# A change to a kernel

A Trainium2 kernel in Tile for eight cores. Each change is traced through the code before it is run; then its result is given, and at the end why.

## The inputs

From the reference program:

~~~python
D_MODEL = 1024
BATCH = 1
SEQ = 256
DEPTH = 1
GRID_W = 64
RET_HEADS = 4
RET_DK = 64
RET_DV = 64
NAT_HEADS = 4
NAT_DIM = 64
NAT_KH = 8
NAT_KW = 16
HGRN_HEADS = 4
HGRN_DK = 64
HGRN_DV = 64
DIFF_HEADS = 4
DIFF_DQK = 64
DIFF_DV = 128
N_BRANCH = 4
CHUNK = 64
Q_BLOCK = 128
N_EXPERTS = 64
TOP_K = 8
N_GROUPS = 8
TOPK_GROUPS = 4
EXPERT_HIDDEN = 256
SHARED_HIDDEN = 256
ROUTED_SCALE = 2.5
MOE_BLOCK = 128
EPS = 1e-5
MASK_VALUE = -1e30
ALPHA = (2.0 * DEPTH) ** 0.25
BETA = (8.0 * DEPTH) ** -0.25
RET_QK = RET_HEADS * RET_DK
RET_V = RET_HEADS * RET_DV
NAT_W = NAT_HEADS * NAT_DIM
HGRN_K = HGRN_HEADS * HGRN_DK
HGRN_V = HGRN_HEADS * HGRN_DV
DIFF_QK = DIFF_HEADS * 2 * DIFF_DQK
DIFF_V = DIFF_HEADS * DIFF_DV
SPLITS = (RET_QK, RET_QK, RET_V, RET_V,
          NAT_W, NAT_W, NAT_W,
          HGRN_K, HGRN_K, HGRN_K, HGRN_V, HGRN_V,
          DIFF_QK, DIFF_QK, DIFF_V)
IN_WIDTH = sum(SPLITS)
kernel_name = 'hybrid_gated_encoder_block'
def setup_float32(seed: int = 0) -> dict:
    key = jax.random.key(0)
    ks = iter(jax.random.split(key, 32))
    nrm = lambda shape, scale: scale * jax.random.normal(next(ks), shape, jnp.float32)
    L, D = DEPTH, D_MODEL
    return {
        'x': nrm((BATCH, SEQ, D), 1.0),
        'ln_in_g': 1.0 + nrm((D,), 0.02),
        'ln_in_b': nrm((D,), 0.02),
        'w_in': nrm((L, D, IN_WIDTH), D ** -0.5),
        'w_gate': nrm((L, D, N_BRANCH * D), D ** -0.5),
        'b_gate': nrm((L, N_BRANCH * D), 0.1),
        'w_br_ret': nrm((L, RET_V, D), RET_V ** -0.5),
        'w_br_nat': nrm((L, NAT_W, D), NAT_W ** -0.5),
        'w_br_hgrn': nrm((L, HGRN_V, D), HGRN_V ** -0.5),
        'w_br_diff': nrm((L, DIFF_V, D), DIFF_V ** -0.5),
        'w_out': nrm((L, D, D), BETA * D ** -0.5),
        'ret_gn': 1.0 + nrm((L, RET_HEADS, RET_DV), 0.02),
        'nat_rpb': nrm((L, NAT_HEADS, 2 * NAT_KH - 1, 2 * NAT_KW - 1), 0.1),
        'hgrn_lb': nrm((L, 2, HGRN_K), 1.0),
        'hgrn_gn': 1.0 + nrm((L, HGRN_HEADS, HGRN_DV), 0.02),
        'diff_lambda': nrm((L, 4, DIFF_DQK), 0.1),
        'diff_subln': 1.0 + nrm((L, DIFF_HEADS, DIFF_DV), 0.02),
        'ln1_g': 1.0 + nrm((L, D), 0.02),
        'ln1_b': nrm((L, D), 0.02),
        'w_router': nrm((L, D, N_EXPERTS), D ** -0.5),
        'router_bias': nrm((L, N_EXPERTS), 0.01),
        'w_e_gate': nrm((L, N_EXPERTS, D, EXPERT_HIDDEN), D ** -0.5),
        'w_e_up': nrm((L, N_EXPERTS, D, EXPERT_HIDDEN), D ** -0.5),
        'w_e_down': nrm((L, N_EXPERTS, EXPERT_HIDDEN, D), BETA * EXPERT_HIDDEN ** -0.5),
        'w_s_gate': nrm((L, D, SHARED_HIDDEN), D ** -0.5),
        'w_s_up': nrm((L, D, SHARED_HIDDEN), D ** -0.5),
        'w_s_down': nrm((L, SHARED_HIDDEN, D), BETA * SHARED_HIDDEN ** -0.5),
        'ln2_g': 1.0 + nrm((L, D), 0.02),
        'ln2_b': nrm((L, D), 0.02),
    }
def setup_float32(seed=0):
    import zlib
    import numpy as np
    out = dict(_drawn_inputs(seed))
    spreads = {}
    factors = {'ret_gn': 3.95,
     'nat_rpb': 3.574,
     'hgrn_gn': 4.619,
     'diff_subln': 3.894,
     'ln2_g': 3.112,
     'ln2_b': 2.739}
    for name, (base, spread) in spreads.items():
        noise = np.random.default_rng([zlib.crc32(name.encode()), seed]).standard_normal(out[name].shape)
        drawn = base * np.exp(spread * noise) if base else spread * noise
        out[name] = jnp.asarray(drawn.astype(out[name].dtype))
    for name, factor in factors.items():
        out[name] = (out[name] * factor).astype(out[name].dtype)
    return out
def setup_inputs():
    return {k: jnp.asarray(v).astype(jnp.bfloat16) for k, v in setup_float32(0).items()}
~~~

## The kernel

This version passes the check below. Parts that the changes do not touch are left out, as marked.

~~~python
import math
from contextlib import ExitStack
import concourse.bass as bass
from concourse import mybir
BF = mybir.dt.bfloat16
F32 = mybir.dt.float32
F16 = mybir.dt.float16
I32 = mybir.dt.int32
U16 = mybir.dt.uint16
AF = mybir.ActivationFunctionType
OP = mybir.AluOpType
AXX = mybir.AxisListType.X
G8 = [list(range(8))]
AX = ("core_a", "core_b", "hbm")
EPS = 1e-5
ALPHA = 2.0 ** 0.25
SL = 64
S2 = 32
NB = 256 // SL - 1
NL = 6
SLOTS = [(0, 1024, 64), (256, 1280, 64), (2048, 3072, 128), (2304, 3136, 128), (768, 3584, 128),
         (2816, 3648, 128), (512, 1536, 64), (2560, 4096, 128), (1792, 4160, 128)]
def input_shard_spec():
    e = (None, AX, None, None)
    return {
        "w_e_gate": e, "w_e_up": e, "w_e_down": e,
        "w_br_ret": (None, None, AX), "w_br_nat": (None, None, AX),
        "w_br_hgrn": (None, None, AX), "w_br_diff": (None, None, AX),
        "w_out": (None, AX, None),
        "w_s_gate": (None, None, AX), "w_s_up": (None, None, AX), "w_s_down": (None, AX, None),
    }
def kernel(tc, ins, outs):
    with ExitStack() as st:
        _body(st, tc, ins, outs)
def _body(st, tc, ins, outs):
    nc = tc.nc
    V, A, PE, PL, SP = nc.vector, nc.scalar, nc.tensor, nc.gpsimd, nc.sync
    cp = st.enter_context(tc.sbuf_pool(name="cp", bufs=1))
    wk = st.enter_context(tc.sbuf_pool(name="wk", bufs=2))
    ps = st.enter_context(tc.psum_pool(name="ps", bufs=8))
    def T(shape, dt, name, tag=None):
        return cp.tile(shape, dt, name=name, tag=tag or name)
    def PS(name, dt=F32):
        return ps.tile([128, 512 if dt == F32 else 1024], dt, name=name, tag="ps")
# ... lines 45 to 53 left out
    PL.iota(cji[:], [[1, 64]], base=0, channel_multiplier=0)
    id16 = T([128, 128], F16, "id16")
    idb = T([128, 128], BF, "idb")
    warm = T([128, 256], F16, "warm")
    for i, v in enumerate((id16, idb)):
        V.memset(v[:], 0.0)
        tc.keep_in_program_order(PL.affine_select(out=v[:], in_=v[:], pattern=[[1, 128]], compare_op=OP.not_equal, fill=1.0, base=0, channel_multiplier=-1))
    V.memset(warm[:], 0.0)
    pin = tc.keep_in_program_order
    def behind(x, *ys):
        for y in ys:
            tc.add_manual_dep(x.ins, y.ins.name, mybir.DependencyInfo(mybir.DependencyClass.Sync, mybir.DependencyReason.DATA),
                              reason="reads what it wrote")
    ybuf = T([128, 2, 256], F16, "ybuf")
    S32 = T([128, 2, 2, 32], F16, "S32")
# ... lines 69 to 75 left out
    A.dma_start(out=rows[0:8, :], in_=ins["ln_in_g"][:].rearrange("(k p) -> k p", p=128))
    A.dma_start(out=rows[8:16, :], in_=ins["ln_in_b"][:].rearrange("(k p) -> k p", p=128))
    xo = T([128, 256], BF, "xo")
    for t in range(2):
        A.dma_start(out=xo[t * 64:(t + 1) * 64, :], in_=ins["x"][0, bass.ds(pid * 16 + t * 128, 16), :].rearrange("pp (q j) -> q pp j", q=4))
# ... lines 81 to 85 left out
    def bulk(out, in_, depth=4):
        d = pin(SP.dma_start(out=out, in_=in_))
        if len(chain) >= depth:
            tc.add_manual_dep(d.ins, chain[-depth].ins.name,
                              mybir.DependencyInfo(mybir.DependencyClass.Sync, mybir.DependencyReason.DATA),
                              reason="limit the transfers in flight")
        chain.append(d)
    wq = wall[:, 7, 0:4608].rearrange("p (k s n) -> p k s n", k=8, s=9)
    for i in (2, 3, 8, 4, 5, 0, 1, 6, 7):
# ... lines 95 to 98 left out
        bulk(wq[:, :, i, :], ins["w_in"][0, :, bass.ds(off, 64)].rearrange("(k p) n -> p k n", p=128))
        if len(chain) == 4:
            SP.dma_start(out=rows[16:48, :], in_=ins["b_gate"][0].rearrange("(k p) -> k p", p=128))
            SP.dma_start(out=rows[48:52, :], in_=ins["diff_subln"][0])
# ... lines 103 to 134 left out
    def load_experts(upto, after=None):
        for o, i in parts[sent[0]:upto]:
            bulk(o, i)
            if after is not None:
                behind(chain[-1], after)
                after = None
        sent[0] = max(sent[0], upto)
# ... lines 142 to 163 left out
    V.tensor_copy(hc[:].unsqueeze(1), hc4[:, bass.ds(h, 1), :])
    scr = wall[:, 5, :].bitcast(F32)
    dist = scr[:, 0:512].bitcast(I32)
    PL.iota(dist.rearrange("p (a b) -> p a b", a=2), [[-128, 2], [1, 256]], base=0, channel_multiplier=-1)
    dd = scr[:, 1024:1536]
    PL.tensor_copy(dd, dist)
    bsi = T([128, 129], I32, "bsi")
# ... lines 171 to 185 left out
    db = T([128, 512], BF, "db")
    ad = scr[:, 512:1024]
    dm = wall[:, 6, 4096:5120].bitcast(F32)
    lamb = T([128, 256], BF, "lamb")
# ... lines 190 to 192 left out
    def keep_warm(n, rhs=None):
        w = wps[0]
        rhs = warm[:] if rhs is None else rhs
        for i in range(n):
            tc.keep_in_program_order(PE.matmul(w[:, 0:256], lhsT=warm[:, 0:128], rhs=rhs, start=True, stop=True))
# ... lines 198 to 212 left out
    rstd = T([128, 2], F32, "rstd")
    xn = T([128, 2, 1024], F16, "xn", "rv")
    for t in range(2):
        for c in range(2):
# ... lines 217 to 220 left out
    for t in range(2):
        pin(A.activation(lnv[:, t:t + 1], mv[:, t, 1:2], AF.Ln, bias=epst[:]))
        pin(A.activation(rstd[:, t:t + 1], lnv[:, t:t + 1], AF.Exp, scale=-0.5))
        pin(V.tensor_scalar(xn[:, t, :], x_sb[:, t, :], mv[:, t, 0:1], rstd[:, t:t + 1], op0=OP.subtract, op1=OP.mult))
    pin(A.activation(db[:], dd, AF.Abs, scale=hc[:, 2:3]))
    pin(A.activation(ad, dd, AF.Abs, scale=hc[:, 1:2]))
    pin(PL.tensor_scalar(dm, dd, hc[:, 0:1], None, op0=OP.mult))
    pin(PL.tensor_tensor(dm, dm, ad, op=OP.subtract))
    pin(PL.affine_select(out=dm.rearrange("p (a b) -> p a b", a=2), in_=dm.rearrange("p (a b) -> p a b", a=2), pattern=[[-128, 2], [1, 256]],
                         compare_op=OP.not_equal, fill=math.log(2.0), base=0, channel_multiplier=-1))
    vecs = T([128, 6, 256], BF, "vecs")
    for i, n in enumerate(["ln_in_g", "ln_in_b", "ln1_g", "ln1_b", "ln2_g", "ln2_b"]):
        src = ins[n][:] if n.startswith("ln_in") else ins[n][0]
        for t in range(2):
            pin(PL.dma_start(out=vecs[t * 64:(t + 1) * 64, i, :], in_=_reap(src, [[256, 4], [0, 16], [1, 256]])))
    rbb = T([128, 64], BF, "rbb")
    pin(PL.dma_start(out=rbb[:], in_=ins["router_bias"][0:1, :].to_broadcast([128, 64])))
    cols = T([128, 64], F32, "cols")
    hT = T([128, 8, 256], F16, "hT", "hT")
    where = {0: (0, 0), 1: (0, 1), 2: (0, 2), 3: (0, 3), 4: (2, 0), 5: (1, 0), 6: (1, 1), 7: (1, 2)}
    KO = (0, 5, 1, 2, 6, 3, 7, 4)
    hcol = T([128, 6], F32, "hcol")
    def head_col(i):
        colp2 = PS("colp2", BF)
        PE.transpose(colp2[:, 0:64], rows[:], idb[0:64, 0:64])
        V.tensor_copy(cols[:, 16:64], colp2[:, 16:64])
        if i == 0:
            V.tensor_scalar(hcol[:, 0:1], cols[:, bass.ds(h + 48, 1)], 0.8, None, op0=OP.mult)
        else:
            V.tensor_copy(hcol[:, 1:2], cols[:, bass.ds(h + 52, 1)])
        for b in range(4):
            PL.tensor_scalar(hcol[:, 2 + b:3 + b], cols[:, bass.ds(pid + (16 + b * 8), 1)], -1.0, None, op0=OP.mult)
    gate = T([128, 4, 256], F16, "gate")
    gps = [PS("gp0"), PS("gp1")]
    for g in gps:
        V.memset(g[:, 0:1], 0.0)
    def gate_mm(b, ks):
        for k in ks:
            tc.keep_in_program_order(PE.matmul(gps[b // 2][:, (b % 2) * 256:(b % 2 + 1) * 256], lhsT=wgt[:, k, b, :], rhs=hT[:, k, :],
                                               start=(k == 0), stop=(k == 7)))
    def gates(half):
        hb = slice(half * 2, half * 2 + 2)
        lg = scr[:, 2048:3072].rearrange("p (b n) -> p b n", b=4)
        for b in (half * 2, half * 2 + 1):
            A.activation(lg[:, b, :], gps[half][:, (b % 2) * 256:(b % 2 + 1) * 256], AF.Exp, bias=hcol[:, 2 + b:3 + b], scale=-1.0)
        ln = A.activation(lg[:, hb, :], lg[:, hb, :], AF.Ln, bias=1.0)
        last = A.activation(gate[:, hb, :], lg[:, hb, :], AF.Exp, scale=-1.0)
        return ln, last
    def rms_tail(oall, g_col, out, mult, v):
        osq = wk.tile([128, 256], BF, name="osq", bufs=1)
        A.activation(osq[:], oall, AF.Square)
        msp = PS("msp")
        PE.matmul(msp[:, 0:256], lhsT=onesq[:, v, :], rhs=osq[:], start=True, stop=True)
        rs = wk.tile([128, 256], F32, name="rs", bufs=1)
        if mult is not None:
            tt = wk.tile([128, 256], F32, name="tt", tag="sg2", bufs=1)
            V.scalar_tensor_tensor(tt[:], oall, g_col, mult, op0=OP.mult, op1=OP.mult)
        A.activation(rs[:], msp[:, 0:256], AF.Ln, bias=epst[:])
        A.activation(rs[:], rs[:], AF.Exp, scale=-0.5)
        if mult is None:
            V.scalar_tensor_tensor(out, oall, g_col, rs[:], op0=OP.mult, op1=OP.mult)
        else:
            V.tensor_tensor(out, tt[:], rs[:], op=OP.mult)
    def proj(out, s, n, rhs_of_k, ks=KO):
        for k in ks:
            pin(PE.matmul(out, lhsT=wq[:, k, s:s + n, :].rearrange("p s n -> p (s n)"), rhs=rhs_of_k(k), start=(k == KO[0]), stop=(k == KO[-1])))
    bsel = T([128, 128], F32, "bsel")
    def own_stats(z, after=None):
        s6 = wk.tile([128, 6], F32, name="s6")
        bn = V.bn_stats(s6[:], z)
        if after is not None:
            tc.add_manual_dep(bn.ins, after.ins.name, mybir.DependencyInfo(mybir.DependencyClass.Sync, mybir.DependencyReason.DATA),
                              reason="not ahead of the arms")
        m2 = wk.tile([128, 2], F32, name="m2")
        V.bn_aggr(m2[:], s6[:])
        V.scalar_tensor_tensor(m2[:, 1:2], m2[:, 0:1], m2[:, 0:1], m2[:, 1:2], op0=OP.mult, op1=OP.add)
        return m2
    def own_stats2(z):
        m2 = wk.tile([128, 2], F32, name="m2")
        V.tensor_scalar(scr[:, 0:256], z, 1.0 / 256, 0.0, op0=OP.mult, op1=OP.add, accum_out=m2[:, 0:1])
        A.activation(scr[:, 256:512], z, AF.Square, scale=1.0 / 16, accum_out=m2[:, 1:2])
        return m2
    def own_norm(z, m2, g, b, outs_, warm=0):
        sp = PS("stp")
        tc.keep_in_program_order(PE.matmul(sp[:, 0:2], lhsT=bsel[:], rhs=m2[:], start=True, stop=True))
        keep_warm(warm)
        rs1 = wk.tile([128, 1], F32, name="rs1")
        pin(V.tensor_scalar(rs1[:], sp[:, 0:1], sp[:, 0:1], sp[:, 1:2], op0=OP.mult, op1=OP.subtract))
        zn = wk.tile([128, 256], F32, name="zn", tag="PQ6", bufs=1)
        A.activation(rs1[:], rs1[:], AF.Ln, bias=epst[:], scale=-1.0)
        pin(V.scalar_tensor_tensor(zn[:], z, sp[:, 0:1], g, op0=OP.subtract, op1=OP.mult))
        A.activation(rs1[:], rs1[:], AF.Exp, scale=-0.5)
        for o in outs_:
            last = V.scalar_tensor_tensor(o, zn[:], rs1[:], b, op0=OP.mult, op1=OP.add)
        return zn, rs1, last
    def split16(v, hl):
        V.tensor_copy(hl[0][:], v[:])
        V.tensor_tensor(hl[1][:], v[:], hl[0][:], op=OP.subtract)
    ah = T([128, 256], F32, "ah")
    ahl = [T([128, 256], F16, "ah_hi"), T([128, 256], F16, "ah_lo")]
    def own_in():
        b0 = V.tensor_scalar(bsi[:, 128:129], bsi[:, 128:129], 79, None, op0=OP.bitwise_and)
        bsf = T([128, 129], F32, "bsf")
        V.tensor_copy(bsf[:], bsi[:])
        V.tensor_scalar(bsel[:], bsf[:, 0:128], bsf[:, 128:129], 0.25, op0=OP.is_equal, op1=OP.mult)
        tc.add_manual_dep(b0.ins, after.ins.name, mybir.DependencyInfo(mybir.DependencyClass.Sync, mybir.DependencyReason.DATA),
                          reason="not ahead of the arms")
        return own_stats(xo[:], after)
    def own_in2():
        own_norm(xo[:], own_m2, vecs[:, 0, :], vecs[:, 1, :], [ah[:]], warm=29)
        V.tensor_scalar(ah[:], ah[:], ALPHA, None, op0=OP.mult)
        split16(ah, ahl)
    SX = T([128, 2, 128], F16, "SX")
    fwd = lambda k: hT[:, k, :]
    rev = lambda k: hT[:, k, ::-1]
    qk = T([64, 2, 256], F16, "qk")
    vt = T([128, 2, 192], F16, "vt")
    def front(n):
        keep_warm(n)
        colp = PS("colp", BF)
        PE.transpose(colp[:, 0:16], rows[0:16, :], idb[0:16, 0:16])
        V.tensor_copy(cols[:, 0:16], colp[:, 0:16])
        tps = [PS("tpv", F16), PS("tpa", F16), PS("tpw", F16)]
        for t in range(2):
            for k in KO:
                i, c = where[k]
                c0 = c * 256 + t * 128
                PE.transpose(tps[i][:, c0:c0 + 128], xn[:, t, k * 128:(k + 1) * 128], id16[:])
            keep_warm(0 if t == 0 else 5)
        for k in KO:
            i, c = where[k]
            i = tps[i][:, c * 256:c * 256 + 256]
            if k < 5:
                pin(V.tensor_scalar(hT[:, k, :], i, cols[:, k:k + 1], cols[:, 8 + k:9 + k], op0=OP.mult, op1=OP.add))
            else:
                pin(A.activation(hT[:, k, :], i, AF.Identity, bias=cols[:, 8 + k:9 + k], scale=cols[:, k:k + 1]))
        qp0 = PS("qp0")
        proj(qp0[:, 0:256], 2, 2, fwd)
        return qp0
    with tc.If(pid < 4) as arm:
        qp = [front(18)]
        gt = wk.tile([128, 64], F32, name="gt", bufs=1)
        pin(V.tensor_tensor(gt[:], ii[:], jl[:], op=OP.is_gt))
        xf = wk.tile([128, 64], F32, name="xf", bufs=1)
        V.tensor_copy(xf[:], xr[:])
        V.tensor_tensor(xf[:], xf[:], gt[:], op=OP.mult)
        lm = wk.tile([128, NL, 64], U16, name="lm", bufs=1)
        V.tensor_scalar(lm[:, 0, :], xr[:], 0.0, None, op0=OP.is_equal)
        V.tensor_tensor(lm[:, 1:NL, :], xf[:].unsqueeze(1).to_broadcast([128, NL - 1, 64]),
                        thr[:].unsqueeze(2).to_broadcast([128, NL - 1, 64]), op=OP.is_ge)
        for v in (S32[:], S128[:], ybuf[0:64, 1, :]):
            pin(V.memset(v, 0.0))
        fp = PS("fp")
        for k in KO:
            for d, r in enumerate((fwd, rev)):
                pin(PE.matmul(fp[64 * d:64 * d + 64, 0:256], lhsT=wq[:, k, 8, :], rhs=r(k), start=(k == KO[0]), stop=(k == KO[-1]), skip_group_check=True))
        qp.append(PS("qp1"))
        proj(qp[1][:, 0:256], 4, 2, fwd)
        head_col(1)
        fe = scr[:, 2048:2816]
        def sig(i, step, src=None, p=slice(0, 128)):
            o = fe[p, i * 256:(i + 1) * 256]
            if step == 1:
                pin(A.activation(o, o, AF.Ln, bias=1.0))
            else:
                pin(A.activation(o, o if src is None else src, AF.Exp, scale=-1.0))
        sig(0, 0, qp[0][0:64, 0:256], slice(0, 64))
        sig(0, 0, _reap(qp[0][64:128, 255:256], [qp[0][64:128, 0:1].ap[0], [-1, 256]]), slice(64, 128))
# ... lines 389 to 394 left out
        q0 = wk.tile([128, 256], F16, name="q0", bufs=1)
        PQ = [wk.tile([128, 2, 256], F16, name=f"PQ{i}", tag=f"PQ{i}", bufs=1) for i in range(8)]
        QL, PR = [p[:, 0, :] for p in PQ], [p[:, 1, :] for p in PQ]
        pin(V.tensor_scalar(QL[0], uu, -1.0, 1.0, op0=OP.mult, op1=OP.add))
        tots = [uu]
        def next_tot():
            lv = len(tots) - 1
            nt = wk.tile([128, 128 >> lv], F32, name=f"tot{lv}", bufs=1)
            tv = tots[-1].rearrange("p (n s) -> p n s", s=2)
            pin(V.tensor_tensor(nt[:], tv[:, :, 0], tv[:, :, 1], op=OP.mult))
            tots.append(nt[:])
# ... lines 406 to 412 left out
        def values_mm(t):
            for k in range(8):
                pin(PE.matmul(vp[:, t * 192:t * 192 + 128], lhsT=hT[:, k, t * 128:(t + 1) * 128],
                              rhs=wq[:, k, 6:8, :].rearrange("p s n -> p (s n)"), start=(k == 0), stop=(k == 7)))
        def values():
            pin(A.copy(vt[:, :, 0:128], vp[:, 0:384].rearrange("p (a b) -> p a b", a=2)[:, :, 0:128]))
        def rest():
            vr = PS("vr")
            for t in range(2):
                pin(PE.matmul(vr[:, t * 64:t * 64 + 64], lhsT=antf[:], rhs=vt[:, 1 - t, 64:128], start=True, stop=True))
            pin(A.copy(vt[:, :, 128:192], vr[:, 0:128].rearrange("p (a b) -> p a b", a=2)))
        def decays():
            pin(A.activation(dm, dm, AF.Exp, bias=ln8[:]))
        def small_level(lv, K, Q):
            for d in range(2):
                lp = PS(f"lp{d}")
                ln = slice(64 * d, 64 * d + 64)
                for t in range(2):
                    for b in range(4):
                        c0 = t * 128 + b * 32
                        mm = PE.matmul(lp[32 * b:32 * b + 32, t * 32:(t + 1) * 32], lhsT=K[ln, c0:c0 + 32], rhs=Q[ln, c0:c0 + 32],
                                       start=True, stop=True, skip_group_check=True)
                        behind(mm, *made)
                pend.append((d, lv, lp))
        def take(todo):
            for d, lv, lp in todo:
                pin(V.copy_predicated(S32[:, d].rearrange("p t i -> p (t i)"), lm[:, lv, :], lp[:, 0:64]))
        pend, made = [], []
        small_level(0, QL[0], q0[:])
        for lv in range(8):
            B = 1 << lv
            K, Q = QL[lv], PR[lv]
# ... lines 445 to 486 left out
            nb = 128 // B
            pq = lambda l, o, du: _reap(PQ[l][:, 0, o:256], [PQ[l][:].ap[0], [256 + du, 2], [2 * B, nb], [1, B]])
            tot = tots[lv]
            tf = _reap(tot[:, 1:2], [tot.ap[0], [-1, 2], [2, nb], [0, B]])
            tt = pin(V.tensor_tensor(pq(lv + 1, 0, B), pq(lv, 0, B), tf, op=OP.mult))
            cpy = pin(A.copy(pq(lv + 1, B, -B), pq(lv, B, -B)))
            behind(tt, *made)
            behind(cpy, *made)
            made = []
            if lv < 3:
                tc.declare_no_dep(cpy.ins, tt.ins.name, reason="other columns")
                made = [tt, cpy]
            if lv < 4:
                next_tot()
# ... lines 501 to 519 left out
        s16 = wk.tile([128, 512], F16, name="s16", bufs=1)
# ... lines 521 to 539 left out
    with arm.Else():
        qp = [front(6), PS("qp1")]
        proj(qp[1][:, 0:256], 4, 2, fwd)
        cpi = wk.tile([128, 1], I32, name="cpi", bufs=1)
        pin(V.tensor_copy(cpi[:], jj[:, 0:1]))
        V.tensor_scalar(cpi[:], cpi[:], 63, None, op0=OP.bitwise_and)
        cpf = wk.tile([128, 1], F32, name="cpf", bufs=1)
        V.tensor_copy(cpf[:], cpi[:])
        V.tensor_scalar(cpf[:], cpf[:], -1.0, 55.0, op0=OP.mult, op1=OP.add)
        V.tensor_scalar(cpf[:], cpf[:], 0.0, 48.0, op0=OP.max, op1=OP.min)
        cjf = wk.tile([128, 64], F32, name="cjf", bufs=1)
        pin(V.tensor_copy(cjf[:], cji[:]))
        V.tensor_scalar(cjf[:], cjf[:], cpf[:], None, op0=OP.subtract)
        c1 = wk.tile([128, 64], F32, name="c1", bufs=1)
        V.tensor_scalar(c1[:], cjf[:], 0.0, None, op0=OP.is_ge)
        cm = wk.tile([128, 64], U16, name="cm", bufs=1)
        V.scalar_tensor_tensor(cm[:], cjf[:], 16.0, c1[:], op0=OP.is_lt, op1=OP.mult)
        r8 = wk.tile([128, 8, 64], BF, name="r8", tag="PQ4", bufs=1)
        pin(A.mul(r8[:], rpb[:].rearrange("p a b c -> p (a b) c"), 8.0))
        pin(V.memset(nb8[:], -8e30))
        dqk = wk.tile([128, 2, 256], F16, name="dqk", bufs=1)
# ... lines 561 to 574 left out
        mx = wk.tile([128, 3, 2], F32, name="mx", bufs=1)
        rsum = wk.tile([128, 3, 2], F32, name="rsum", bufs=1)
        ex = [wk.tile([128, 2, 256], F16, name=f"ex{m}", tag=f"PQ{m}", bufs=1) for m in range(3)]
        def maxima(m):
            pin(V.tensor_reduce(mx[:, m, :], sc[m][:].rearrange("p (a b) -> p a b", a=2), axis=AXX, op=OP.max))
            pin(V.tensor_scalar(mx[:, m, :], mx[:, m, :], -0.125, None, op0=OP.mult))
        def exps(m):
            for t in range(2):
                pin(A.activation(ex[m][:, t, :], sc[m][:, t * 256:(t + 1) * 256], AF.Exp, bias=mx[:, m, t:t + 1], scale=0.125,
                                 accum_out=rsum[:, m, t:t + 1]))
        maxima(0)
        maxima(1)
        exps(0)
        pin(A.copy(qk[:].rearrange("p a b -> p (a b)"), rp[0:64, :]))
        lp_ = wk.tile([128, 2, 64], F32, name="lp_", bufs=1)
        lv4 = lamb[:].rearrange("p (a b c) -> p a b c", a=2, b=2)
        pin(V.tensor_tensor(lp_[:], lv4[:, :, 0, :], lv4[:, :, 1, :], op=OP.mult))
        ls = wk.tile([128, 2], F32, name="ls", bufs=1)
        V.tensor_reduce(ls[:], lp_[:], axis=AXX, op=OP.add)
        pin(A.activation(ls[:], ls[:], AF.Exp))
        lam = wk.tile([128, 1], F32, name="lam", bufs=1)
        V.scalar_tensor_tensor(lam[:], ls[:, 0:1], 0.2, ls[:, 1:2], op0=OP.add, op1=OP.subtract)
        exps(1)
        sc.append(PS("sc2"))
# ... lines 599 to 601 left out
                          start=False, stop=(t == 1), skip_group_check=True))
        vp = PS("vp")
        for t in range(2):
            for k in range(8):
                PE.matmul(vp[:, t * 192:t * 192 + 192], lhsT=hT[:, k, t * 128:(t + 1) * 128],
                          rhs=wq[:, k, 6:9, :].rearrange("p s n -> p (s n)"), start=(k == 0), stop=(k == 7))
        maxima(2)
        exps(2)
        A.copy(vt[:].rearrange("p a b -> p (a b)"), vp[:, 0:384])
        head_col(0)
        for b in range(2):
            gate_mm(b, range(8))
        for m in range(3):
            V.reciprocal(rsum[:, m, :], rsum[:, m, :])
        V.tensor_scalar(rsum[:, 1, :], rsum[:, 1, :], lam[:], None, op0=OP.mult)
        pT = wall[:, 6, 5120:6144].bitcast(F16).rearrange("p (a b c) -> p a b c", a=2, b=2)
        for w, m in enumerate((0, 2)):
            tpp = PS("tpp", F16)
            for t in range(2):
                if m == 0:
                    V.tensor_scalar(ex[1][:, t, :], ex[1][:, t, :], rsum[:, 1, t:t + 1], None, op0=OP.mult)
                    V.scalar_tensor_tensor(ex[0][:, t, :], ex[0][:, t, :], rsum[:, 0, t:t + 1], ex[1][:, t, :], op0=OP.mult, op1=OP.subtract)
                else:
                    V.tensor_scalar(ex[2][:, t, :], ex[2][:, t, :], rsum[:, 2, t:t + 1], None, op0=OP.mult)
                for jt in range(2):
                    PE.transpose(tpp[:, jt * 256 + t * 128:jt * 256 + t * 128 + 128], ex[m][:, t, jt * 128:(jt + 1) * 128], id16[:])
            (V.tensor_copy if w == 0 else A.copy)(pT[:, w, :, :].rearrange("p a b -> p (a b)"), tpp[:, 0:512])
        pv = PS("pv")
        pn = PS("pn")
        for jt in range(2):
            PE.matmul(pv[:, 0:256], lhsT=vt[:, jt, 64:192], rhs=pT[:, 0, jt, :], start=(jt == 0), stop=(jt == 1))
        for jt in range(2):
            PE.matmul(pn[0:64, 0:256], lhsT=vt[:, jt, 0:64], rhs=pT[:, 1, jt, :], start=(jt == 0), stop=(jt == 1))
        V.tensor_copy(ybuf[0:64, 1, :], pn[0:64, 0:256])
        rms_tail(pv[:, 0:256], hcol[:, 0:1], ybuf[:, 0, :], None, 1)
        for b in range(2, 4):
            gate_mm(b, range(8))
        keep_warm(16)
    yall = T([128, 8, 2, 256], F16, "yall", "yall")
    with tc.collective(replica_groups=G8, shared_outs=[yall[:]], sems=1) as cc:
        (r0,) = cc.sems
        i0 = cc.remote_dma_broadcast_einops(yall[:, :, 0, :], ybuf[:, 0, :], remote_sem=r0, repeat="R p f -> S p R f")
        i1 = cc.remote_dma_broadcast_einops(yall[0:64, :, 1, :], ybuf[0:64, 1, :], remote_sem=r0, repeat="R p f -> S p R f")
        cc.wait_inc(r0, 32, acquire=[yall[:]])
    keep_warm(20)
    ln0, after = gates(0)
    load_experts(9, ln0)
    gates(1)
    own_m2 = own_in()
    mb = [[PS("mb0"), PS("mb1")] for t in range(2)]
    for t in range(2):
        ts = slice(t * 128, t * 128 + 128)
        for c in range(4):
            f, l = c == 0, c == 3
            pin(PE.matmul(mb[t][0][:, 0:128], lhsT=wA[0:64, c, :], rhs=yall[0:64, c, 0, ts], start=f, stop=l, skip_group_check=True))
            pin(PE.matmul(mb[t][1][:, 0:128], lhsT=wA[64:128, c, :], rhs=yall[64:128, c, 0, ts], start=f, stop=l, skip_group_check=True))
        for c in range(4):
            pin(PE.matmul(mb[t][0][:, 128:256], lhsT=wN[:, c, :], rhs=yall[0:64, 4 + c, 1, ts], start=(c == 0), stop=(c == 3), skip_group_check=True))
        for c in range(4):
            pin(PE.matmul(mb[t][1][:, 128:256], lhsT=wD[:, c, :], rhs=yall[:, 4 + c, 0, ts], start=(c == 0), stop=(c == 3), skip_group_check=True))
    keep_warm(6)
    m16 = T([128, 256], F16, "m16")
    def to_owners(name, evac, mid, res, upto=0):
        pm = T([128, 2, 1024], F16, "pm" + name, "pm")
        rv = T([128, 8, 256], F16, "rv" + name, "rv")
        last = evac(pm)
        sm = PS("sm" + name)
        with tc.collective(replica_groups=G8, shared_outs=[rv[:]], sems=1) as cc:
            (r,) = cc.sems
            for t in range(2):
                cc.remote_dma_broadcast_einops(rv[t * 64:t * 64 + 64], pm[:, t, :], remote_sem=r, rearrange="R (S pp) (q j) -> S (q pp) R j",
                                               sizes=dict(pp=16, q=4))
            cc.wait_inc(r, 32, acquire=[rv[:]])
        load_experts(upto, last)
        mid()
        rs_ = [rv[:, r, :] for r in range(8)] + [v[:] for v in res]
        for i, v in enumerate(rs_):
            PE.matmul(sm[:, 0:256], lhsT=id16[:], rhs=v, start=(i == 0), stop=(i == len(rs_) - 1))
        return sm
    def evac_m(pm):
        tt_ = lambda *a, **k: tc.keep_in_program_order(V.tensor_tensor(*a, **k))
        for t in range(2):
            ts = slice(t * 128, t * 128 + 128)
            mg = [wk.tile([128, 2, 128], F16, name=f"mg{a}") for a in range(2)]
            for a in range(2):
                tt_(mg[a][:], mb[t][a][:, 0:256].rearrange("p (b n) -> p b n", b=2), gate[:, 2 * a:2 * a + 2, ts], op=OP.mult)
            tt_(mg[0][:], mg[0][:], mg[1][:], op=OP.add)
            tt_(m16[:, ts], mg[0][:, 0, :], mg[0][:, 1, :], op=OP.add)
            for n in range(2):
                pp = PS("pmp")
                PE.matmul(pp[:], lhsT=m16[:, ts], rhs=wo[:, n * 512:(n + 1) * 512], start=True, stop=True)
                cp = (A.copy if (n == 0 or t == 0) else V.tensor_copy)(pm[:, t, n * 512:(n + 1) * 512], pp[:])
        return cp
    sm = to_owners("1", evac_m, own_in2, ahl, 16)
    h16 = T([128, 256], F16, "h16")
    h1 = T([128, 256], F32, "h1")
    zn1, rs1, hop = own_norm(sm[:, 0:256], own_stats2(sm[:, 0:256]), vecs[:, 2, :], vecs[:, 3, :], [h16[:]])
    iom = T([128, NB + 2, SL], F16, "iom")
    PL.tensor_copy(iom[:, 0:NB + 1, :], ioi[:])
    PL.memset(iom[:, NB + 1, :], 5000.0)
    htm = T([128, 2, 1024], F16, "htm", "yall")
    with tc.collective(replica_groups=G8, shared_outs=[htm[:]], sems=1) as cc:
        (r,) = cc.sems
        cc.remote_dma_broadcast_einops(htm[:], h16[:], remote_sem=r, repeat="R (t q pp) j -> S (R pp) t (q j)", sizes=dict(t=2, q=4, pp=16))
        cc.wait_inc(r, 16, acquire=[htm[:]])
    load_experts(20, hop)
    keep_warm(9)
    top_ = PS("to", F16)
    for jh in range(2):
        pin(PE.transpose(top_[:, jh * 128:(jh + 1) * 128], h16[:, jh * 128:(jh + 1) * 128], id16[:]))
    keep_warm(3)
    hTo = T([128, 2, 4, 32], F16, "hTo")
    for t in range(2):
        V.tensor_copy(hTo[:, :, :, t * 16:(t + 1) * 16],
                      top_[:, 0:256].rearrange("p (jh t q pp) -> p t jh q pp", jh=2, t=2, q=4)[:, t])
    lgp = PS("lgp")
    for k in range(8):
        pin(PE.matmul(lgp[0:32, 0:64], lhsT=hTo[:, k % 2, k // 2, :], rhs=wr[:, k, :], start=(k == 0), stop=(k == 7)))
    keep_warm(13)
    sc_ = T([32, 64], F32, "sc_")
    A.activation(sc_[:], lgp[0:32, 0:64], AF.Exp, scale=-1.0)
    A.activation(sc_[:], sc_[:], AF.Ln, bias=1.0)
    A.activation(sc_[:], sc_[:], AF.Exp, scale=-1.0)
    tc.keep_in_program_order(A.preload_act_table_set("silu_and_others"))
    bi = T([32, 64], F32, "bi")
    V.tensor_tensor(bi[:], sc_[:], rbb[0:32, :], op=OP.add)
    g8 = T([32, 8, 8], F32, "g8")
    for g in range(8):
        V.max(g8[:, g, :], bi[:, g * 8:(g + 1) * 8])
    gs = T([32, 8], F32, "gs")
    V.tensor_tensor(gs[:], g8[:, :, 0], g8[:, :, 1], op=OP.add)
    pen = T([32, 8], F32, "pen")
    gm8 = T([32, 8], F32, "gm8")
    mk_ = T([32, 64], F32, "mk_")
    t8 = T([32, 8], F32, "t8")
    ws = T([32, 1], F32, "ws")
    V.max(gm8[:], gs[:])
    V.tensor_scalar(pen[:], gs[:], gm8[:, 3:4], -1e30, op0=OP.is_lt, op1=OP.mult)
    V.tensor_tensor(bi[:].rearrange("p (g e) -> p g e", g=8), bi[:].rearrange("p (g e) -> p g e", g=8),
                    pen[:].unsqueeze(2).to_broadcast([32, 8, 8]), op=OP.add)
    V.max(t8[:], bi[:])
    V.scalar_tensor_tensor(mk_[:], bi[:], t8[:, 7:8], sc_[:], op0=OP.is_ge, op1=OP.mult, accum_out=ws[:])
    wsum = V.tensor_scalar(ws[:], ws[:], 1e-20, None, op0=OP.add)
    cwo = T([32, 64], F16, "cwo")
    V.reciprocal(ws[:], ws[:])
    pin(V.tensor_scalar(cwo[:], mk_[:], ws[:], 2.5, op0=OP.mult, op1=OP.mult))
    cl16 = T([128, 2, 8], F16, "cl16")
    with tc.collective(replica_groups=G8, shared_outs=[cl16[:]], sems=1) as cc:
        (r,) = cc.sems
        cc.remote_dma_broadcast_einops(cl16[:], cwo[:], remote_sem=r, rearrange="R (t pp) (S e) -> S (R pp) t e", sizes=dict(t=2, e=8))
        cc.wait_inc(r, 16, acquire=[cl16[:]])
    load_experts(48, wsum)
    hTb = T([128, 8, 256], F16, "hTb")
    for e in range(2):
        tq = PS("tq", F16)
        for k in range(4):
            for t in range(2):
                kk = k * 2 + e
                PE.transpose(tq[:, k * 256 + t * 128:k * 256 + t * 128 + 128], htm[:, t, kk * 128:(kk + 1) * 128], id16[:])
        for c in range(2):
            pin((V.tensor_copy if e == 1 and c == 1 else A.copy)(hTb[:].rearrange("p (c k e) n -> p e c k n", e=2, c=2)[:, e, c],
                                                                 tq[:, c * 512:(c + 1) * 512].rearrange("p (k n) -> p k n", k=2)))
    hk = lambda k: hTb[:, k, :]
    sgp = PS("gps")
    for k in (0, 2, 4, 6, 1, 3, 5, 7):
        pin(PE.matmul(sgp[0:64, 0:256], lhsT=wsg[:, k, :, :].rearrange("p u n -> p (u n)"), rhs=hk(k), start=(k == 0), stop=(k == 7)))
    keep_warm(6)
    ssl = wk.tile([32, 256], F16, name="ssl", bufs=1)
    A.activation(ssl[:], sgp[0:32, 0:256], AF.Silu)
    shid = wk.tile([32, 256], F16, name="shid", bufs=1)
    pin(V.tensor_tensor(shid[:], sgp[32:64, 0:256], ssl[:], op=OP.mult))
    D = [[PS(f"D{t}{n}") for n in range(2)] for t in range(2)]
# ... lines 774 to 785 left out
    pos = T([128, 2, 8], F16, "pos")
    V.scalar_tensor_tensor(pos[:].rearrange("p t e -> p (t e)"), msk[:].rearrange("p t e -> p (t e)"), -1000.0, pp_[:, 0:16], op0=OP.mult, op1=OP.add)
    P = T([128, 2, 8, SL], F16, "P")
    for hf in range(2):
# ... lines 790 to 799 left out
    def counts():
        V.tensor_copy(cnt[:, 0:8], pp_[0:1, 16:24])
        V.max(top[:], cnt[:, 0:8])
        V.max_index(out=idx[:], in_max=top[:], in_values=cnt[:, 0:8])
        V.tensor_scalar(flg[:, 0:1], idx[:, 0:1], 1.0, None, op0=OP.mult)
        V.scalar_tensor_tensor(flg[:, 1:2], top[:, 0:1], float(-S2), top[:, 1:2], op0=OP.add, op1=OP.max)
        V.tensor_scalar(flg[:, 3:4], top[:, 0:1], float(SL + S2), None, op0=OP.is_le)
        V.tensor_scalar(flg[:, 2:3], flg[:, 3:4], float(-NB), float(NB + 1), op0=OP.mult, op1=OP.add)
        V.tensor_copy(flgi[:, 0:3], flg[:, 0:3])
        for i in range(NB - 1, 0, -1):
            V.tensor_scalar(cnt[:, 8 * i:8 * i + 8], cnt[:, 0:8], float(-SL * (i + 1)), None, op0=OP.add)
        V.tensor_scalar(cnt[:, 0:8], cnt[:, 0:8], float(-SL), None, op0=OP.add)
        fe1 = T([1, 1], F32, "fe1")
        V.tensor_scalar(fe1[:], flg[:, 0:1], -1000.0, None, op0=OP.add)
        oh = T([1, 8], F32, "oh")
        V.tensor_scalar(oh[:], iom[0:1, 0, 0:8], fe1[:], flg[:, 3:4], op0=OP.is_equal, op1=OP.mult)
        V.scalar_tensor_tensor(cnt[:, 0:8], oh[:], -1000.0, cnt[:, 0:8], op0=OP.mult, op1=OP.add)
        V.tensor_scalar(cnt[:], cnt[:], 0.0, None, op0=OP.max)
        V.tensor_copy(cnti[:], cnt[:])
    xg = T([128, 2, 8, 4 * SL], F16, "xg")
    wsl = T([128, 4], F32, "wsl")
    PT = T([128, 4, 2, 128], F16, "PT")
    def gather(hf):
        for k2 in range(4):
            gp_ = PS("gps")
            for kk in range(2):
                k = k2 * 2 + kk
                for t in range(2):
                    PE.matmul(gp_[:, kk * 4 * SL:(kk + 1) * 4 * SL], lhsT=htm[:, t, k * 128:(k + 1) * 128],
                              rhs=P[:, t, 4 * hf:4 * hf + 4, :].rearrange("p e s -> p (e s)"), start=(t == 0), stop=(t == 1))
            (A.copy if k2 % 2 == 0 else V.tensor_copy)(xg[:, hf, 2 * k2:2 * k2 + 2, :].rearrange("p k n -> p (k n)"), gp_[:, 0:8 * SL])
    def slots_back():
# ... lines 832 to 840 left out
        for p in range(4):
            for t in range(2):
                PE.transpose(tp2[0:2 * SL, (p * 2 + t) * 128:(p * 2 + t + 1) * 128], P[:, t, 2 * p:2 * p + 2, :].rearrange("p e s -> p (e s)"), id16[:])
        A.copy(PT[0:2 * SL].rearrange("p a b c -> p (a b c)"), tp2[0:2 * SL, :])
    hids, ys = {}, {}
    def gate_up(p):
# ... lines 847 to 855 left out
        sl = wk.tile([128, 4 * SL], F32, name="sl", tag=f"PQ{p % 2}", bufs=1)
        A.activation(sl[:], gu[:, 0:4 * SL], AF.Silu)
        hids[p] = wk.tile([128, 2, 2, SL], F16, name="hid", tag=f"PQ{2 + p % 2}", bufs=1)
        return V.tensor_tensor(hids[p][:].rearrange("p a b c -> p (a b c)"), gu[:, 4 * SL:8 * SL], sl[:], op=OP.mult)
    def down(p):
        ys[p] = wk.tile([128, 1024], F16, name="y", tag=f"y{p % 2}", bufs=1)
        for n in range(2):
# ... lines 863 to 869 left out
            else:
                A.activation(ys[p][0:2 * SL, 512:1024], yp[0:2 * SL, :], AF.Copy, scale=wsl[0:2 * SL, p:p + 1])
        return ev
    def scatter(p, last, ts=(0, 1)):
        for t in ts:
            for n in range(2):
                (pin if p == 3 else id)(PE.matmul(D[t][n][:], lhsT=PT[0:2 * SL, p, t, :], rhs=ys[p][0:2 * SL, n * 512:(n + 1) * 512], start=False, stop=last, skip_group_check=True))
    def extra_steps(e, blk):
        X = {}
        W = lambda a, b: wall[:, bass.ds(e, 1), a:b].rearrange("p a n -> p (a n)")
        def w1(shape, dt, name):
            return wk.tile(shape, dt, name=name, bufs=1)
        def pick():
            P2 = X["P2"] = w1([128, 2, SL], F16, "P2")
            io = iom[:, bass.ds(blk, 1), :].rearrange("p a s -> p (a s)")
            V.tensor_tensor(P2[:], io.unsqueeze(1).to_broadcast([128, 2, SL]), pos[:, :, bass.ds(e, 1)].to_broadcast([128, 2, SL]), op=OP.is_equal)
            X["c2"] = w1([128, 2], F16, "c2")
            V.tensor_copy(X["c2"][:].unsqueeze(2), cl16[:, :, bass.ds(e, 1)])
        def fetch():
# ... lines 889 to 896 left out
            for t in range(2):
                PE.transpose(tp3[0:SL, t * 128:(t + 1) * 128], P2[:, t, :], id16[:])
            X["PT"] = w1([SL, 256], F16, "PT2")
            A.copy(X["PT"][:], tp3[0:SL, 0:256])
# ... lines 901 to 918 left out
        def dn():
            y2 = X["y"] = w1([SL, 1024], F16, "y2")
            for n in range(2):
                yp = PS("yp")
                for ht in range(2):
                    o0 = 4096 + ht * 1024 + n * 512
                    PE.matmul(yp[0:SL, :], lhsT=X["hid"][:, ht, :], rhs=W(o0, o0 + 512),
                              start=(ht == 0), stop=(ht == 1))
                if n == 0:
                    V.tensor_scalar(y2[:, 0:512], yp[0:SL, :], X["ws"][:], None, op0=OP.mult)
                else:
                    A.activation(y2[:, 512:1024], yp[0:SL, :], AF.Copy, scale=X["ws"][:])
        def back():
            for t in range(2):
                for n in range(2):
                    PE.matmul(D[t][n][:], lhsT=X["PT"][:, t * 128:(t + 1) * 128], rhs=X["y"][:, n * 512:(n + 1) * 512], start=False, stop=False, skip_group_check=True)
        return pick, fetch, gu, dn, back
    def more_steps(e, blk):
        X = {}
        def w1(shape, dt, name):
            return wk.tile(shape, dt, name=name, bufs=1)
        def pick():
            X["P"] = w1([128, 2, 2, S2], F16, "P3")
            for t in range(2):
                V.tensor_tensor(X["P"][:, t], iom[:, bass.ds(blk, 1), 0:S2].to_broadcast([128, 2, S2]),
                                pos[:, t, bass.ds(e, 1)].unsqueeze(2).to_broadcast([128, 2, S2]), op=OP.is_equal)
            X["c"] = w1([128, 2], F16, "c3")
            V.tensor_copy(X["c"][:].unsqueeze(2), cl16[:, :, bass.ds(e, 1)])
        def fetch():
# ... lines 948 to 955 left out
            for t in range(2):
                PE.transpose(tp3[0:2 * S2, t * 128:(t + 1) * 128], P3[:, t].rearrange("p c s -> p (c s)"), id16[:])
            X["PT"] = w1([2 * S2, 256], F16, "PT3")
            A.copy(X["PT"][:], tp3[0:2 * S2, 0:256])
# ... lines 960 to 964 left out
        def gu():
            g_ = PS("gu")
            for u in range(2):
                for ht in range(2):
                    c0 = u * 2 * S2 + ht * S2
                    for k in range(8):
                        o0 = k * 256 + ht * 128
                        pin(PE.matmul(g_[:, c0:c0 + S2], lhsT=wx[u][:, o0:o0 + 128], rhs=X["xg"][:, k, :], start=(k == 0), stop=(k == 7)))
            sl = w1([128, 2 * S2], F32, "sl3")
            A.activation(sl[:], g_[:, 0:2 * S2], AF.Silu)
            X["hid"] = w1([128, 2, S2], F16, "hid3")
            V.tensor_tensor(X["hid"][:].rearrange("p a b -> p (a b)"), g_[:, 2 * S2:4 * S2], sl[:], op=OP.mult)
        def dn():
            y3 = X["y"] = w1([2 * S2, 512], F16, "y3")
            yp = [PS("yp") for n in range(2)]
            for ht in range(2):
                for n in range(2):
                    o0 = ht * 1024 + n * 512
                    pin(PE.matmul(yp[n][S2 * n:S2 * n + S2, :], lhsT=X["hid"][:, ht, :], rhs=wx[2][:, o0:o0 + 512], start=(ht == 0), stop=(ht == 1)))
            V.tensor_scalar(y3[0:S2, :], yp[0][0:S2, :], X["ws"][0:S2, :], None, op0=OP.mult)
            A.activation(y3[S2:2 * S2, :], yp[1][S2:2 * S2, :], AF.Copy, scale=X["ws"][S2:2 * S2, :])
        def back():
            for t in range(2):
                for n in range(2):
                    r = slice(S2 * n, S2 * n + S2)
                    pin(PE.matmul(D[t][n][:], lhsT=X["PT"][r, t * 128:(t + 1) * 128], rhs=X["y"][r, :], start=False, stop=True, skip_group_check=True))
        return pick, fetch, gu, dn, back
    gather(0)
    gather(1)
    counts()
    bx = nc.values_load(flgi[0:1, 2:3], min_val=0, max_val=NB + 1)
    e1 = nc.values_load(flgi[0:1, 0:1], min_val=0, max_val=7)
    left = nc.values_load(flgi[0:1, 1:2], min_val=0, max_val=256)
    wx = [T([128, 2048], BF, "wx_" + tag, tag) for tag in ("hT", "hTb", "pm")]
    def copy_wx(u, *ys_):
        cp = V.tensor_copy(wx[u][:].unsqueeze(1), wall[:, bass.ds(e1, 1), u * 2048:(u + 1) * 2048])
        behind(cp, *ys_)
    pick, fetch, gu1, dn1, back1 = more_steps(e1, bx)
    pin(V.scalar_tensor_tensor(h1[:], zn1[:], rs1[:], vecs[:, 3, :], op0=OP.mult, op1=OP.add))
    V.tensor_scalar(h1[:], h1[:], ALPHA, None, op0=OP.mult)
    h1l = [T([128, 256], F16, "h1_hi"), T([128, 256], F16, "h1_lo")]
    split16(h1, h1l)
    gate_up(0)
    slots_back()
    pick()
    gate_up(1)
    down(0)
    fetch()
    scatter(0, False)
    down(1)
    gate_up(2)
    scatter(1, False)
    down(2)
    hid3 = gate_up(3)
    copy_wx(0, hid3)
    copy_wx(1, hid3)
    scatter(2, False)
    with tc.If(left > SL):
        with tc.For_i(0, 8 * NB) as u:
            cu = nc.values_load(cnti[0:1, bass.ds(u, 1)], min_val=0, max_val=256)
            with tc.If(cu > 0):
                for f in extra_steps(u % 8, u // 8 + 1):
                    f()
    copy_wx(2, down(3))
    gu1()
    scatter(3, False, (0,))
    dn1()
    scatter(3, False, (1,))
    back1()
    def evac_f(pm):
        for t in range(2):
            for n in range(2):
                (V.tensor_copy if n == 0 else A.copy)(pm[:, t, n * 512:(n + 1) * 512], D[t][n][:])
        tc.keep_in_program_order(A.preload_act_table_set("natural_log_exp_and_others"))
    def keep_warm2():
        wps[0] = PS("w1")
        keep_warm(14)
    sm2 = to_owners("2", evac_f, keep_warm2, h1l)
    ov = T([128, 256], BF, "ov")
    own_norm(sm2[:, 0:256], own_stats2(sm2[:, 0:256]), vecs[:, 4, :], vecs[:, 5, :], [ov[:]])
    oa = [T([128, 1024], BF, f"oa{t}", tag) for t, tag in enumerate(("hT", "hTb"))]
    with tc.collective(replica_groups=G8, shared_outs=[v[:] for v in oa], sems=2) as cc:
        r = cc.sems
        for t in range(2):
            cc.remote_dma_broadcast_einops(oa[t][:], ov[t * 64:t * 64 + 64, :], remote_sem=r[t], repeat="R (q pp) j -> S (R pp) (q j)", sizes=dict(q=4, pp=16))
        for t in range(2):
            cc.wait_inc(r[t], 16, acquire=[oa[t][:]])
            SP.dma_start(out=outs[0][0, t * 128:(t + 1) * 128, :], in_=oa[t][:])
def _reap(ap, dims):
    return bass.AP(tensor=ap.tensor, offset=ap.offset, ap=[list(d) for d in dims], runtime_checks=ap.runtime_checks)
~~~

## The check

Each version is built for the chip and then run in the instruction-level simulator with its race detector on. The run must end, and the outputs must be finite and agree with the reference within bounds. A version can fail by a data race, a semaphore race, a deadlock, NaN or inf, wrong values, a read of memory that it has not written, or a refusal by the build. The simulator fills memory that was never written with NaN and refuses most reads of bytes that still belong to an earlier tile. Tile gives a tile its slot at its first write; tiles of one tag take their slots in the order in which the code first writes them, while other ready work may be reordered; a deadlock over slots is found when the kernel is built. The race detector takes semaphore waits and drains, with what follows from them, as order. Queue order serves between TensorE's matmuls and transposes, except in the row-tile case below; on another engine it does not order a compute instruction's write after an earlier compute instruction's read, whatever the distance. It also counts as data races, when nothing orders them, two engines on one PSUM bank and 32-partition quadrant, reads included; two matmuls from different row tiles of one tiling mode into one bank and quadrant; and two Pool instructions in which different Q7 cores both read or both write the same 16 partitions, the cores being counted from each operand's start partition. A wait on an engine's compute instruction covers its earlier compute instructions. Most reads of SBUF or PSUM bytes last written under another tensor's name are refused, padding included.

## Change 1, to the kernel above

~~~diff
--- before.py
+++ after.py
@@ -295,10 +295,13 @@
         V.bn_aggr(m2[:], s6[:])
         V.scalar_tensor_tensor(m2[:, 1:2], m2[:, 0:1], m2[:, 0:1], m2[:, 1:2], op0=OP.mult, op1=OP.add)
         return m2
-    def own_stats2(z):
+    def own_stats2(z, made):
         m2 = wk.tile([128, 2], F32, name="m2")
-        V.tensor_scalar(scr[:, 0:256], z, 1.0 / 256, 0.0, op0=OP.mult, op1=OP.add, accum_out=m2[:, 0:1])
-        A.activation(scr[:, 256:512], z, AF.Square, scale=1.0 / 16, accum_out=m2[:, 1:2])
+        ju = [wk.tile([128, 256], F16, name=f"ju{i}", tag=f"PQ{2 + i}", bufs=1) for i in range(2)]
+        a = V.tensor_scalar(ju[0][:], z, 1.0 / 256, 0.0, op0=OP.mult, op1=OP.add, accum_out=m2[:, 0:1])
+        b = A.activation(ju[1][:], z, AF.Square, scale=1.0 / 16, accum_out=m2[:, 1:2])
+        tc.declare_no_dep(b.ins, a.ins.name, reason="other columns")
+        behind(b, made)
         return m2
     def own_norm(z, m2, g, b, outs_, warm=0):
         sp = PS("stp")
@@ -676,8 +679,8 @@
         mid()
         rs_ = [rv[:, r, :] for r in range(8)] + [v[:] for v in res]
         for i, v in enumerate(rs_):
-            PE.matmul(sm[:, 0:256], lhsT=id16[:], rhs=v, start=(i == 0), stop=(i == len(rs_) - 1))
-        return sm
+            sums = PE.matmul(sm[:, 0:256], lhsT=id16[:], rhs=v, start=(i == 0), stop=(i == len(rs_) - 1))
+        return sm, sums
     def evac_m(pm):
         tt_ = lambda *a, **k: tc.keep_in_program_order(V.tensor_tensor(*a, **k))
         for t in range(2):
@@ -692,10 +695,10 @@
                 PE.matmul(pp[:], lhsT=m16[:, ts], rhs=wo[:, n * 512:(n + 1) * 512], start=True, stop=True)
                 cp = (A.copy if (n == 0 or t == 0) else V.tensor_copy)(pm[:, t, n * 512:(n + 1) * 512], pp[:])
         return cp
-    sm = to_owners("1", evac_m, own_in2, ahl, 16)
+    sm, sums1 = to_owners("1", evac_m, own_in2, ahl, 16)
     h16 = T([128, 256], F16, "h16")
     h1 = T([128, 256], F32, "h1")
-    zn1, rs1, hop = own_norm(sm[:, 0:256], own_stats2(sm[:, 0:256]), vecs[:, 2, :], vecs[:, 3, :], [h16[:]])
+    zn1, rs1, hop = own_norm(sm[:, 0:256], own_stats2(sm[:, 0:256], sums1), vecs[:, 2, :], vecs[:, 3, :], [h16[:]])
     iom = T([128, NB + 2, SL], F16, "iom")
     PL.tensor_copy(iom[:, 0:NB + 1, :], ioi[:])
     PL.memset(iom[:, NB + 1, :], 5000.0)
@@ -1039,9 +1042,9 @@
     def keep_warm2():
         wps[0] = PS("w1")
         keep_warm(14)
-    sm2 = to_owners("2", evac_f, keep_warm2, h1l)
+    sm2, sums2 = to_owners("2", evac_f, keep_warm2, h1l)
     ov = T([128, 256], BF, "ov")
-    own_norm(sm2[:, 0:256], own_stats2(sm2[:, 0:256]), vecs[:, 4, :], vecs[:, 5, :], [ov[:]])
+    own_norm(sm2[:, 0:256], own_stats2(sm2[:, 0:256], sums2), vecs[:, 4, :], vecs[:, 5, :], [ov[:]])
     oa = [T([128, 1024], BF, f"oa{t}", tag) for t, tag in enumerate(("hT", "hTb"))]
     with tc.collective(replica_groups=G8, shared_outs=[v[:] for v in oa], sems=2) as cc:
         r = cc.sems
~~~

### Trace

1. The diff, hunk by hunk.
 - `own_stats2(z, made)`: the throwaway outputs leave `scr[:, 0:256]` and `scr[:, 256:512]` (F32) for two F16 [128, 256] tiles `ju0` and `ju1` with tags `PQ2` and `PQ3`, pool `wk`, `bufs=1`. The two statistics instructions are named `a` (VectorE) and `b` (ScalarE). `tc.declare_no_dep(b.ins, a.ins.name, ...)` is added, then `behind(b, made)`. The operand `z` and the two columns of `m2` are the same as before.
 - `to_owners`: the last matmul of the summing loop is kept as `sums` and returned beside `sm`.
 - Call 1: `sm, sums1 = ...`, and `sums1` goes into `own_stats2`.
 - Call 2: the same with `sm2, sums2`.

2. Names and returns. `rs_` has 8 rows of `rv` plus two residual halves, so 10 entries. The loop runs i = 0 (start), 1 to 8, and 9 (stop). `sums` is therefore the matmul with `stop=(i == len(rs_) - 1)`, and it is bound on every path. Both callers unpack two values, and no other caller of `to_owners` or `own_stats2` is printed. `behind(x, *ys)` uses `x.ins` and `y.ins.name`; PE.matmul results are already used in that way in `small_level`. Nothing is left open here.

3. Is the F16 output beside an F32 accumulator legal? `accum_out=m2[:, 0:1]` and `m2[:, 1:2]` stay F32. The printed `exps` has this form on ScalarE: an F16 `ex` with `accum_out=rsum[...]` in F32. On VectorE only the elementwise output narrows, and it goes to SBUF, so the 4-byte rule for PSUM writes does not bear on it. Each instruction has one PSUM tensor input, `z`. The values z/256 and (z/16)² are far from F16 overflow at these scales, and nobody reads them.

4. Slots. `PQ2` and `PQ3` have one slot each. In the first arm they hold [128, 2, 256] F16 tiles of 1024 bytes, in the second arm `ex2` uses `PQ2`, and later `hids[p]` uses `PQ{2 + p % 2}`. A `ju` tile is 512 bytes, so the slot does not grow.
 - Call 1 comes after the arms and before `gate_up(0)`. Order on `PQ2`: arm tile, `ju0`, `hid` 0, `hid` 2, second `ju0`. Order on `PQ3`: arm tile, `ju1`, `hid` 1, `hid` 3, second `ju1`.
 - The second `ju1` needs the readers of `hids[3]`, which are matmuls of `down(3)` (partly left out). These precede `evac_f` by way of `ys[3]`, the scatter and `D`.
 - A `ju` tile has no reader, so it can be released after its single writer. `hid` 0 waits only for `a`, which waits for nothing later.
 No cycle over slots shows up in this order.

5. `m2` has two slots and three uses: `own_m2`, call 1 and call 2. Each is read by the `bsel` matmul of its own `own_norm`, so the third use finds the first slot free. `a` writes column 0 and `b` writes column 1, bytes 0 to 3 and 4 to 7 of each partition. Those SBUF bytes are disjoint, and that agrees with the reason given, "other columns".

6. What did the old edge from `a` to `b` carry? Both instructions read `z`. At call 1 `z` is `sm[:, 0:256]`, and `sm = PS("sm" + name)` is a PSUM tile of [128, 512] F32, exactly one 2 KiB bank on all 128 partitions. So `a` is a VectorE read of that bank in all four quadrants, and `b` is a ScalarE read of the same columns of the same bank in the same four quadrants. The Trainium skill's PSUM page counts VectorE reading against ScalarE reading as a collision on one bank and quadrant. It reports the error on every execute of that pairing, with wrong data for the colliding readers.

7. Does something still order them after the change? The edge that Tile would draw for a shared bank runs from `a` to `b`, and `tc.declare_no_dep(b.ins, a.ins.name, reason="other columns")` names exactly that pair. The declared reason covers `m2` but not `z`. What is left:
 - `a` waits for the sums on TensorE, which write `sm`.
 - `b` waits for the same sums through `behind(b, made)`.
 Both are thus released by the same matmul, i = 9. That is a common predecessor and puts neither before the other.

8. An indirect order, `a` before `b`: `b` would need a wait on VectorE work at or after `a`. Its other operands are `ju1`, whose slot was freed by work before the sums, and `m2`, whose slot was freed by earlier `own_norm` work. Neither of these needs `a`. The first instruction that does need `a` is the `bsel` matmul reading `m2[:]`, and it needs `b` as well.
 Order `b` before `a`: `a` needs the sums, the slot of `ju0` and the slot of `m2`, and none of these rests on `b`. The engines are VectorE and ScalarE, with separate queues, so queue order offers nothing.

9. Does the precedent in the arms cover this? There `tc.declare_no_dep(cpy.ins, tt.ins.name, reason="other columns")` joins `tt` and `cpy`, whose operands are `PQ` tiles and `tot`, all in SBUF. Two engines reading one SBUF tile is no conflict. The new pair differs in the one place that counts: its source is PSUM.

10. Call 2 has the same shape: `sm2` is one bank, `b` waits for `sums2`, and `a` waits for `sums2`. Later readers of the bank are ordered. The VectorE `zn` write reads `z`, but it follows `rs1`, which follows `sp`, which needs both columns of `m2`. So only the pair `a`/`b` is bare, twice per run and on all eight cores.

11. Freed uses of `scr`: `scr[:, 0:512]` keeps its earlier tenants (`dist`, `ad` and others are set well before), and removing two writes at its front takes away only edges of those writes. No printed line reads those junk columns afterwards.

12. Weighing. Build legality and arithmetic closed on printed lines, and slots did but for the left-out lines of `down`. The fault stands on every schedule: VectorE and ScalarE read one PSUM bank in the same quadrants right after the same matmul, with the only edge between them declared away. The race detector counts reads by two engines on one bank and quadrant, so it should report a data race first at call 1, on the bank of `sm`. The forecast is B.

Verdict before the run: it fails with a data race (chance of passing: 5 in 100).

### Result

The version failed with a data race.

~~~text
concourse.bass_interp.WorkerRaceCondition: Worker process crashed during simulation: 1 (exit code 1), 2 (exit code 1), 3 (exit code 1), 4 (exit code 1), 5 (exit code 1), 6 (exit code 1), 8 (exit code 1)
Worker 1 raised bass_rust.PsumBankConflict: PSUM bank conflict (core 0): DVE READ(sm1_1077) and the earlier Activation READ(sm1_1077) both use PSUM bank 1, partitions 0-31, and nothing orders them: the earlier instruction is Activation instruction #55 and engine DVE is only synchronized with Activation instructions through #54. Two engines may not access one 2048-byte PSUM bank within the same 32-partition quadrant at the same time, reads included and whether or not their bytes overlap (here partitions 0-127 on Activation and 0-127 on DVE): the bank is one single-ported RAM per partition and t [cut]
Prior Instruction I-1147 : ACT Activation wait:S[PE_88]>=362 out=[dt.float16@ju1_1145_set:[[256, 128], [1, 256]], dt.float32@m2_1143_set+1:[[2, 128], [1, 1]]] in=[dt.float32@sm1_1077_set:[[512, 128], [1, 256]], 0, 0.0625, 0] func=ActivationFunctionType.Square  update:S[Activation_88]++1 layer=timed_kernel
Current Instruction I-1146 : DVE TensorScalarPtr wait:S[PE_88]>=362 out=[dt.float16@ju0_1144_set:[[256, 128], [1, 256]], dt.float32@m2_1143_set:[[2, 128], [1, 1]]] in=[dt.float32@sm1_1077_set:[[512, 128], [1, 256]], 0.00390625, 0] op0=AluOpType.mult reverse0=False op1=AluOpType.add reverse1=False apply_transpose=False is_tensor_scalar_addr=False is_scalar_tensor_tensor=False is_tensor_tensor_scan=False negate_second_output=False  update:S[DVE_88]++1 layer=timed_kernel
Prior Instruction Traceback:
File "kernel.py", line 34, in kernel
E
~~~

## Why change 1 failed

Another version passed the same check. Against the failing version (the hunks that bear on the fault; 3 others are left out):

~~~diff
--- before.py
+++ after.py
@@ -295,13 +295,10 @@
         V.bn_aggr(m2[:], s6[:])
         V.scalar_tensor_tensor(m2[:, 1:2], m2[:, 0:1], m2[:, 0:1], m2[:, 1:2], op0=OP.mult, op1=OP.add)
         return m2
-    def own_stats2(z, made):
+    def own_stats2(z):
         m2 = wk.tile([128, 2], F32, name="m2")
-        ju = [wk.tile([128, 256], F16, name=f"ju{i}", tag=f"PQ{2 + i}", bufs=1) for i in range(2)]
-        a = V.tensor_scalar(ju[0][:], z, 1.0 / 256, 0.0, op0=OP.mult, op1=OP.add, accum_out=m2[:, 0:1])
-        b = A.activation(ju[1][:], z, AF.Square, scale=1.0 / 16, accum_out=m2[:, 1:2])
-        tc.declare_no_dep(b.ins, a.ins.name, reason="other columns")
-        behind(b, made)
+        V.tensor_scalar(scr[:, 0:256], z, 1.0 / 256, 0.0, op0=OP.mult, op1=OP.add, accum_out=m2[:, 0:1])
+        A.activation(scr[:, 256:512], z, AF.Square, scale=1.0 / 16, accum_out=m2[:, 1:2])
         return m2
     def own_norm(z, m2, g, b, outs_, warm=0):
         sp = PS("stp")
~~~

The rule comes from the check text, the message and the Trainium skill's PSUM page: two engines may not touch one bank and 32-partition quadrant unordered, reads included.

`a = V.tensor_scalar(ju[0][:], z, ...)` and `b = A.activation(ju[1][:], z, AF.Square, ...)` both read `sm[:, 0:256]`, on all 128 partitions of one bank. `tc.declare_no_dep(b.ins, a.ins.name, reason="other columns")` drops the edge between them. The reason fits `m2`, whose columns 0 and 1 are separate SBUF bytes, but not `z`. `behind(b, made)` puts `b` behind the last summing matmul, where `a` already stands. The message shows it: I-1146 and I-1147 both carry `wait:S[PE_88]>=362`, and DVE is synchronized only through Activation #54 while the read is #55.

The passing kernel has the same two reads without `declare_no_dep`, so Tile serializes the shared bank. Hunk 1 brings that form back, which cures the race and does not merely silence the check. The three hunks left out are not printed here; they are given as not bearing on the fault.

A chip can be harmed: with the two streams made to overlap, the skill's PSUM page measured ScalarE read against VectorE read on one bank and quadrant as a collision on 20 of 20 executes, and colliding readers mostly get wrong data.

The trace in hindsight. The forecast was right, and by the real cause. Steps 6 to 8 decided it: one bank, one common predecessor, no other edge.

Step 2 is false in "already used in that way": in `small_level` the matmul is only the first argument of `behind`, while `sums` is passed as a later one.
Step 8 is false for call 1 in "freed by earlier `own_norm` work": `m2` has two slots and call 1 is the second use, so its slot had no printed earlier tenant.
Step 11 is false in "`dist`, `ad`": `ad` is `scr[:, 512:1024]`, outside `scr[:, 0:512]`.

Step 4 leaned on left-out lines of `down`. The result settles that the build accepts the version and that call 1 fails first; call 2 was not run.

To carry over. When `declare_no_dep` is put between two engines' instructions because their outputs are separate, check their inputs as well: a shared PSUM bank and quadrant needs the edge, or another order between the two, even if both only read, and a common predecessor does not give one.
